# A change to a kernel

A Trainium2 kernel in raw Bass. Each change is traced through the code before it is run; then its result is given, and at the end why.

## The inputs

From the reference program:

~~~python
D_MODEL = 2048
BATCH = 1
SEQ = 512
DEPTH = 1
CHUNK = 64
ATT_HEADS = 16
ATT_KV_HEADS = 4
ATT_GROUP = ATT_HEADS // ATT_KV_HEADS
ATT_HEAD_DIM = 64
ATT_Q_WIDTH = ATT_HEADS * ATT_HEAD_DIM
ATT_KV_WIDTH = ATT_KV_HEADS * ATT_HEAD_DIM
WINDOW = 128
WINDOW_CHUNKS = WINDOW // CHUNK
HG_HEADS = 8
HG_KEY_DIM = 128
HG_VAL_DIM = 128
HG_K_WIDTH = HG_HEADS * HG_KEY_DIM
HG_V_WIDTH = HG_HEADS * HG_VAL_DIM
D_FF = 5504
CONV_WIDTH = 3
N_MOD = 6
EPS = 1e-6
IN_SPLIT_SIZES = (ATT_Q_WIDTH, ATT_KV_WIDTH, ATT_KV_WIDTH, HG_K_WIDTH, HG_K_WIDTH, HG_V_WIDTH, HG_V_WIDTH, D_MODEL, D_MODEL)
IN_WIDTH = ATT_Q_WIDTH + 2 * ATT_KV_WIDTH + 2 * HG_K_WIDTH + 2 * HG_V_WIDTH + 2 * D_MODEL
kernel_name = 'hybrid_swa_sink_hgrn2_convffn_block'
_drawn_inputs = setup_inputs
def setup_inputs(seed: int = 0) -> dict:
    key = jax.random.key(seed)
    ks = jax.random.split(key, 20)
    f32 = jnp.float32
    def dense(k, shape, fan_in):
        return jax.random.normal(k, shape, f32) * fan_in ** -0.5
    def gain(k, shape):
        return 1.0 + 0.02 * jax.random.normal(k, shape, f32)
    return {
        'x': jax.random.normal(ks[0], (BATCH, SEQ, D_MODEL), f32),
        'c': jax.random.normal(ks[1], (BATCH, D_MODEL), f32),
        'w_mod': dense(ks[2], (DEPTH, D_MODEL, N_MOD * D_MODEL), D_MODEL),
        'b_mod': 0.02 * jax.random.normal(ks[3], (DEPTH, N_MOD * D_MODEL), f32),
        'pre_mix_norm': gain(ks[4], (DEPTH, D_MODEL)),
        'w_in': dense(ks[5], (DEPTH, D_MODEL, IN_WIDTH), D_MODEL),
        'attn_sinks': jax.random.normal(ks[6], (DEPTH, ATT_HEADS), f32),
        'hg_lower_bounds': 0.1 * jax.random.normal(ks[7], (DEPTH + 1, HG_K_WIDTH), f32),
        'hg_out_norm': gain(ks[8], (DEPTH, HG_V_WIDTH)),
        'w_branch_a': dense(ks[9], (DEPTH, ATT_Q_WIDTH, D_MODEL), ATT_Q_WIDTH),
        'w_branch_b': dense(ks[10], (DEPTH, HG_V_WIDTH, D_MODEL), HG_V_WIDTH),
        'w_out': dense(ks[11], (DEPTH, D_MODEL, D_MODEL), D_MODEL),
        'post_mix_norm': gain(ks[12], (DEPTH, D_MODEL)),
        'pre_ffn_norm': gain(ks[13], (DEPTH, D_MODEL)),
        'w_ffn_up': dense(ks[14], (DEPTH, D_MODEL, 2 * D_FF), D_MODEL),
        'ffn_conv_w': dense(ks[15], (DEPTH, CONV_WIDTH, D_FF), CONV_WIDTH),
        'ffn_conv_b': 0.02 * jax.random.normal(ks[16], (DEPTH, D_FF), f32),
        'w_ffn_down': dense(ks[17], (DEPTH, D_FF, D_MODEL), D_FF),
        'post_ffn_norm': gain(ks[18], (DEPTH, D_MODEL)),
    }
def setup_inputs(seed=0):
    import zlib
    import numpy as np
    out = dict(_drawn_inputs(seed))
    spreads = {}
    factors = {'pre_mix_norm': 4.715,
     'hg_lower_bounds': 8.0,
     'hg_out_norm': 6.868,
     'post_mix_norm': 5.176,
     'pre_ffn_norm': 13.019,
     'ffn_conv_b': 44.198,
     'post_ffn_norm': 71.17}
    for name, (base, spread) in spreads.items():
        noise = np.random.default_rng([zlib.crc32(name.encode()), seed]).standard_normal(out[name].shape)
        drawn = base * np.exp(spread * noise) if base else spread * noise
        out[name] = jnp.asarray(drawn.astype(out[name].dtype))
    for name, factor in factors.items():
        out[name] = (out[name] * factor).astype(out[name].dtype)
    return out
~~~

## The kernel

This version passes the check below. Parts that the changes do not touch are left out, as marked.

~~~python
from contextlib import ExitStack
import numpy as np
import concourse.bass as bass
from concourse import mybir
F32 = mybir.dt.float32
F32R = mybir.dt.float32r
I32 = mybir.dt.int32
ALU = mybir.AluOpType
ACT = mybir.ActivationFunctionType
AX = mybir.AxisListType
ds = bass.ds
P = 128
T = 512
D = 2048
KT = D // P
# ... lines 16 to 25 left out
RAW = 4
SPL = 2
PIECE = 1024
# ... lines 29 to 35 left out
P2 = P1 + HEADS * HEAD_PIECES
PAIR_PIECES = 12
P3 = P2 + KT // 2 * PAIR_PIECES
P4 = P3 + 32
WHOLE = 3
CUT = FB - WHOLE
PS = P4 + 4 * WHOLE
P5 = PS + 7 * CUT
PAIRS = (FB - 1) // 2
# ... lines 45 to 52 stand in the diff
PAIR_MODS = 16
N1 = P1
N2 = N1 + HEADS * HEAD_PIECES
MODS_PAIRS = 6
NM = N2 + PAIR_PIECES - (PAIR_PIECES + PAIR_MODS)
N3 = N2 + KT // 2 * PAIR_PIECES + MODS_PAIRS * PAIR_MODS
MODS_LAST = MODS_HEAD + MODS_PAIRS * PAIR_MODS
SUMS_LAST = MODS_LAST // 8
N4 = N3 + 32
NS = N4 + 4 * WHOLE
N5 = NS + 4 * (CUT // 2)
H = T // 2
# ... lines 65 to 84 left out
def block_kernel(nc, x, c, w_mod, b_mod, pre_mix_norm, w_in, attn_sinks, hg_lower_bounds, hg_out_norm,
# ... lines 86 to 97 left out
    sum_scr = nc.dram_tensor("sum_scratch", [PAIRS, P, PIECE], F32, kind="Internal").ap()
    u_scr = nc.dram_tensor("u_scratch", [OP_GROUPS, P, 2, H], F32, kind="Internal").ap()
    x2_scr = nc.dram_tensor("x2_scratch", [TT, P, D], F32, kind="Internal").ap()
    with ExitStack() as ctx:
        sb = lambda name, shape, dt=F32: ctx.enter_context(nc.sbuf_tensor(name, shape, dt))
# ... lines 103 to 114 left out
        RH = layouts(
            64,
            [("h_hi", [P, KT, T], F32R), ("h_lo", [P, KT, T], F32R)],
            [("x_again", [P, TT, D], F32), ("gain1", [P, D], F32),
             ("out_hi", [P, 3, PIECE], F32R), ("out_lo", [P, 3, PIECE], F32R)],
            [("y2", [P, TT, D], F32), ("op_hi", [P, 2, 2, 2, H], F32R), ("op_lo", [P, 2, 2, 2, H], F32R),
             ("op_sum", [P, 2, 2, H], F32), ("raw_more", [P, 3, PIECE], F32)],
# ... lines 122 to 128 left out
        y2, op_hi, op_lo, op_sum, raw_more = (RH[2][n] for n in ("y2", "op_hi", "op_lo", "op_sum", "raw_more"))
        RO = layouts(
            96,
            [("x_in", [P, TT, D], F32), ("xT", [P, KT, T], F32), ("square_junk", [P, D], F32),
# ... lines 133 to 143 left out
            [("o_lo", [P, 2 * HEADS, T], F32R), ("o_hi", [P, 2 * HEADS, T], F32R), ("merged", [P, KT, T], F32)],
            [("y1", [P, TT, D], F32), ("m_hi", [P, KT, T], F32R), ("m_lo", [P, KT, T], F32R)],
            [("y1_kept", [P, TT, D], F32), ("x2_last", [P, D], F32),
             ("up_hi", [P, 2, PIECE], F32R), ("up_lo", [P, 2, PIECE], F32R)],
            [("act", [P, FB, T], F32), ("gain2", [P, D], F32), ("left_hi", [P, T], F32R)],
            [("kv_kept", [P, 12, 256], F32), ("start_hi", [P, 2, PIECE], F32R), ("start_lo", [P, 2, PIECE], F32R)],
            [(f"t{n}", [P, 8, T], F32R) for n in (1, 2, 3)]
            + [("y21", [P, 8, H], F32), ("y_top", [P, 2, 8, H], F32), ("y22", [P, 8, H], F32)],
            [("t_home", [P, 6, 8, H], F32R), ("raw_odd", [P, 4, PIECE], F32), ("sums", [P, 2, PIECE], F32),
# ... lines 153 to 159 stand in the diff
                      + [RO[0]["mods_low"][:, i] for i in range(4)])
        kvT, v_nat = RO[1]["kvT"], RO[1]["v_nat"]
        L = RO[2]
        o_raw, kcur, vcur, prob, probT = (L[n] for n in ("o_raw", "kcur", "vcur", "prob", "probT"))
        qa, iraw, qh, zf, gh, key, cum = (L[n] for n in ("qa", "iraw", "qh", "zf", "gh", "key", "cum"))
        ex, rx, vn, kdn, dif, eb, qb, S = (L[n] for n in ("ex", "rx", "vn", "kdn", "dif", "eb", "qb", "S"))
        state, xlev, lev_mask = (L[n] for n in ("state", "xlev", "lev_mask"))
        dist, band, bias_t = (L[n] for n in ("dist", "band", "bias_t"))
        gtmps = [kdn[:, 2 * i:2 * i + 2, :].rearrange("p a b -> p (a b)") for i in range(2)]
        o_lo, o_hi, merged = (RO[3][n] for n in ("o_lo", "o_hi", "merged"))
        y1, m_hi, m_lo = RO[4]["y1"], RO[4]["m_hi"], RO[4]["m_lo"]
        x2_last = RO[5]["x2_last"]
# ... lines 172 to 177 stand in the diff
        g2_in = [y1[:, t, 3 * 512:] for t in range(TT)]
        RW = layouts(
            16,
            [(f"raw{i}", [P, PIECE], F32) for i in range(RAW)],
            [("raw_below", [P, RAW - 1, PIECE], F32), ("first_hi", [P, 2, H], F32R), ("first_lo", [P, 2, H], F32R)])
        raw = [RW[0][f"raw{i}"] for i in range(RAW)]
        first_hi, first_lo = RW[1]["first_hi"], RW[1]["first_lo"]
        w_hi = [sb(f"w_hi{i}", [P, PIECE], F32R) for i in range(SPL)]
        w_lo = [sb(f"w_lo{i}", [P, PIECE], F32R) for i in range(SPL)]
        START_HI = w_hi + [RO[7]["start_hi"][:, i] for i in range(2)]
        START_LO = w_lo + [RO[7]["start_lo"][:, i] for i in range(2)]
        def w_pair(g, looped=0):
# ... lines 190 to 197 left out
            if P4 <= g < P4 + 2:
                return RO[5]["up_hi"][:, g - P4], RO[5]["up_lo"][:, g - P4]
# ... lines 200 to 209 left out
        RS = layouts(
            8,
            [("small", [P, 4, T], F32)],
            [("w_hi_third", [P, PIECE], F32R), ("w_lo_third", [P, PIECE], F32R)])
# ... lines 214 to 219 left out
        S_HI = w_hi + [RO[9]["s_hi2"], RO[9]["s_hi3"]]
        S_LO = w_lo + [RO[9]["s_lo2"], RO[9]["s_lo3"]]
# ... lines 222 to 229 left out
        a1 = sb("a1", [P, 2, KT])
# ... lines 231 to 235 left out
        st = sb("st", [P, 64])
# ... lines 237 to 266 left out
        landed = [sem(f"raw_landed{i}") for i in range(RAW)]
# ... lines 268 to 301 left out
        gain_landed, x3_landed = sem("gain_landed"), sem("x3_landed")
# ... lines 303 to 307 left out
        back_landed = sem("back_landed")
        down_landed, LANDED_0 = mod_landed[:SLOTS], 16 * (MODS_HEAD // MODS_IN)
        act_back, sum_stored, STORED_0 = g2_landed[:2], g2_landed[2:], 16 * KT
        u_stored, U_STORED_0 = [k_stored, v_stored], 8 * 16
        u_landed, U_LANDED_0 = x2_stored[:2], 16
        bank_done, DONE_0 = x_turned, KT
        bank_kept, KEPT_0 = xT_ready, KT
        quarter_step, QUARTER_0 = x2_rms, TT
        left_hi_ready, LEFT_HI_0 = x2_root, TT
        left_lo_ready, LEFT_LO_0 = vec_ready, 2
        down_sums, op_step = sem("down_sums"), sem("op_step")
        op_hi_ready, op_lo_ready = sem("op_hi_ready"), sem("op_lo_ready")
        bank_added, y_added, b_weighed = (sem(n) for n in ("bank_added", "y_added", "b_weighed"))
        out_ready, READY_0 = v_ready, 2
        y2_sq, SQ_0 = c_exp, 1
# ... lines 323 to 355 left out
        def cut_landed(eng, s, it, q):
            if s % 2 == 0:
                n = NS + 4 * (s // 2) + q
                eng.wait_ge(landed[n % RAW], 16 * (n // RAW + 1) + it * 16)
# ... lines 360 to 365 left out
        def cut_moving(p):
            t = [RO[8][f"t{n}"][:] for n in (1, 2, 3)]
# ... lines 368 to 374 left out
        def form_no(st, which, j):
            if st < 3:
                return 2 * PAIRS * st + 2 * j + which
            return 6 * PAIRS + 1 + j + (j >= LEFT_B_AT)
        LEFT_A, LEFT_B = 6 * PAIRS, 6 * PAIRS + 1 + LEFT_B_AT
        TAIL = PAIRS - KEPT
        def load_no(st, which, j):
# ... lines 382 to 385 left out
            return 7 * PAIRS + 1 + j + (j >= LEFT_B_AT)
        LEFT_LOADS = {LEFT_A: 7 * PAIRS, LEFT_B: 7 * PAIRS + 1 + LEFT_B_AT}
# ... lines 388 to 392 left out
        def sums_done(st, j, n=0):
# ... lines 394 to 398 left out
                return load_no(2, 1 + which, j), sums_done(2, j, which)
            if which == 1 - st:
                return load_no(st, 1, j), sums_done(st, j)
            return load_no(st, 0, j), 0
        def ring_no(f):
            return f - (f > LEFT_B)
        def is_kept(f):
            return f >= form_no(3, 0, TAIL)
        def form_pair(f):
# ... lines 408 to 414 stand in the diff
            return RING_HI[ring_no(f) % 3][:], RING_LO[ring_no(f) % 3][:]
        def group_of(j):
            return (j + 1) // 2
        def group_tiles(g):
            return (0, 1) if g == 0 else (2 * g - 1, 2)
        def op_no(st, which, g):
            return 2 * st * OP_GROUPS + (g if st == 3 else 2 * g + which) + 1
        def operand(st, which, g):
            if st == 0 and g == 0:
                return first_hi[:, which:which + 1, :], first_lo[:, which:which + 1, :]
            n = group_tiles(g)[1]
            par = (st * OP_GROUPS + g) % 2
            side = g // 2 % 2 if st == 3 else which
            return op_hi[:, side, par, 0:n, :], op_lo[:, side, par, 0:n, :]
        def op_free(eng, st, which, g):
            if st == 3:
                t, w, h = (2, g // 2, OP_GROUPS - 2 + g % 2) if g < 4 else (3, 0, g - 4)
                eng.wait_ge(multiplied, P5 + form_no(t, w, 2 * h) + 1)
                return
            n = st * OP_GROUPS + g - 2
            if n <= 0:
                eng.wait_ge(multiplied, P5)
                return
            t, h = divmod(n, OP_GROUPS)
            eng.wait_ge(multiplied, P5 + form_no(t, which, 2 * h) + 1)
        def op_step_no(st, g, n=0):
# ... lines 441 to 450 stand in the diff
            return act_t[:, k:k + n, half * H:half * H + H]
        def act_arrived(eng, g):
            if g:
                eng.wait_ge(act_back[g % 2], STORED_0 + 32 * ((g + 1) // 2))
        def op_source(st, which, g):
            n = group_tiles(g)[1]
            if st == 0 and which == 1:
                return first_sum[:].rearrange("p (k t) -> p k t", k=1) if g == 0 else op_sum[:, 0, 0:n, :]
            if st == 1:
                return op_sum[:, which, 0:n, :]
            if st == 2 and which == 0:
                return op_sum[:, g % 2, 0:n, :]
            return act_half(st >= 2, g, st == 2)
        def quarter(name, b):
            t0, c0 = {"a0": (0, 0), "a1": (2, 0), "b0": (0, PIECE), "b1": (2, PIECE)}[name]
            return y2[:, t0 + b // 2, c0 + (b % 2) * 512:c0 + (b % 2) * 512 + 512]
        def quarter_row(name, i):
            t0, c0 = {"a0": (0, 0), "a1": (2, 0), "b0": (0, PIECE), "b1": (2, PIECE)}[name]
            return y2[:, t0 + i, c0:c0 + PIECE]
        ENDS = {"p0": (0, form_no(0, 0, PAIRS - 1)), "p4": (3, form_no(0, 1, PAIRS - 1)), "p1": (6, form_no(1, 0, PAIRS - 1)),
                "p6": (9, form_no(1, 1, PAIRS - 1)), "p2": (12, form_no(2, 0, PAIRS - 1)), "p5": (15, None),
                "left1": (19, LEFT_B), "left0": (22, None), "p3": (26, None)}
        def bank_ready(eng, name, b):
            n, f = ENDS[name]
            if b < 3 or f is None:
                eng.wait_ge(bank_done, DONE_0 + n + b + 1)
# ... lines 477 to 492 left out
        def _(sp):
            last = [None] * RAW
            def load(n, it, kind, idx, idx_per, src, looped=()):
# ... lines 496 to 504 left out
                dst = raw[slot][:, PIECE - kt * src.shape[2]:].rearrange("p (k n) -> p k n", k=kt)
                sp.dma_start(dst, src).then_inc(landed[slot], 16)
# ... lines 507 to 601 left out
            def cut_load(s, it, q):
                half, part = {X11: (0, 0), X21: (0, 1), X22: (1, 1), X12: (1, 0)}[q]
                sem_ = landed[(NS + q) % RAW] if s % 2 == 0 else rows_landed[q]
# ... lines 605 to 616 left out
            def down_src(st, which, j):
# ... lines 618 to 620 left out
                return w_down_t[:, k_block(part, j), cols * PIECE:cols * PIECE + PIECE]
# ... lines 622 to 646 left out
            def left_load(f, cols):
                down_load(LEFT_LOADS[f], w_down_t[:, LEFT, cols * PIECE:cols * PIECE + PIECE])
            for st in range(4):
                if st == 3:
                    left_load(LEFT_A, 0)
                for j in range(PAIRS):
                    if st == 3 and j == LEFT_B_AT:
# ... lines 654 to 658 left out
            for i in range(TT + 1):
                r = ROW_ORDER[min(i, TT - 1)]
                n, cols = (2 * i + 2, slice(0, D)) if i < TT - 1 else (TT + i, slice((i - TT + 1) * PIECE, (i - TT + 2) * PIECE))
                sp.wait_ge(out_ready, READY_0 + n)
                sp.dma_start(out_rows[r][:, cols], y2[:, r, cols]).then_inc(out_stored, 16)
            sp.wait_ge(out_stored, OUT_0 + 16 * (TT + 1))
        def split_hi(act, g, n, it=0, gp=0, np_=0):
            act.wait_ge(landed[n % RAW], 16 * (n // RAW + 1) + it * (16 * (np_ // RAW)))
# ... lines 667 to 669 left out
        def split_lo(dve, g, n, it=0, gp=0):
            dve.wait_ge(hi_ready, g + 1 + it * gp)
            w_h, w_l = w_pair(g, gp)
            dve.tensor_tensor(w_l[:], raw[n % RAW][:], w_h[:].bitcast(F32), ALU.subtract).then_inc(lo_ready, 1)
# ... lines 674 to 676 left out
        def _(pe):
# ... lines 678 to 1075 left out
            def banks_free(st, which, b):
# ... lines 1077 to 1085 left out
                else:
                    pe.wait_ge(bank_added, b + 1)
            def four_banks(which, f, op, free=None, end=None):
                wh, wl = form_pair(f)
                ah, al = op
                for b in range(4):
# ... lines 1092 to 1096 left out
                    if end is not None and b < end:
                        mm.then_inc(bank_done, 1)
                if end != 4:
                    mm.then_inc(multiplied, 1)
            def down_step(st, which, j, opens=False, end=None):
                f, g = form_no(st, which, j), group_of(j)
                pe.wait_ge(lo_ready, P5 + f + 1)
                pe.wait_ge(op_lo_ready, max(2, op_no(st, which, g)))
                hi, lo = operand(st, which, g)
                k = j - group_tiles(g)[0]
# ... lines 1107 to 1118 left out
            for j in range(TAIL):
                if j == LEFT_B_AT:
                    pe.wait_ge(lo_ready, P5 + LEFT_B + 1)
                    four_banks(1, LEFT_B, left_half(1), lambda b: pe.wait_ge(bank_added, 4 + b + 1), 3)
                if j == LEFT_B_AGAIN:
                    four_banks(1, LEFT_B, left_half(0), lambda b: pe.wait_ge(bank_added, 8 + b + 1), 4)
                down_step(3, 0, j)
            def last_three(b, j):
# ... lines 1127 to 1129 left out
                k = j - group_tiles(group_of(j))[0]
                return three(DOWN_BANKS[0][b], (hi[:, k, t * P:t * P + P], lo[:, k, t * P:t * P + P]),
                             (wh[:, c * 512:c * 512 + 512], wl[:, c * 512:c * 512 + 512]), False, j == PAIRS - 1)
            for j in range(TAIL, PAIRS):
                pe.wait_ge(lo_ready, P5 + form_no(3, 0, j) + 1)
                pe.wait_ge(op_lo_ready, op_no(3, 0, group_of(j)))
                for b in range(2):
                    mm = last_three(b, j)
                    if j == PAIRS - 1:
                        mm.then_inc(bank_done, 1)
            for b in range(2, 4):
                for j in range(TAIL, PAIRS):
                    mm = last_three(b, j)
                mm.then_inc(bank_done, 1)
        @block.scalar
        def _(act):
# ... lines 1146 to 1158 left out
            A_(rms, ssq, ACT.Sqrt, scale=1.0 / D, bias=eps_c).then_inc(root_ready, 1)
            def modulate(kb):
# ... lines 1161 to 1163 left out
                A_(hx, xT[:, kb, :], ACT.Identity, scale=a1[:, 0, kb:kb + 1], bias=modc[:, MOD_SH1 + kb:MOD_SH1 + kb + 1]
# ... lines 1165 to 1390 left out
            for i in range(TT):
# ... lines 1392 to 1399 left out
                A_(rms[:, i:i + 1], ssq[:, i:i + 1], ACT.Sqrt, scale=1.0 / D, bias=eps_c).then_inc(root_ready, 1)
# ... lines 1401 to 1407 left out
                A_(rms2[:, i:i + 1], ssq2[:, i:i + 1], ACT.Sqrt, scale=1.0 / D, bias=eps_c).then_inc(x2_root, 1)
            def keep_y(kb):
                act.wait_ge(h2x, kb + 1)
                if kb < 8:
                    act.copy(RO[8]["y_top"][:, :, kb, :], small[:, kb % 4, :].rearrange("p (h t) -> p h t", h=2)).then_inc(hh_ready, 1)
                else:
                    act.copy(y_raw[22][:, kb - 8, :], small[:, kb % 4, H:T]).then_inc(hh_ready, 1)
            for kb in range(KT):
# ... lines 1416 to 1419 left out
                A_(small[:, kb % 4, :], TURN6[kb % 6], ACT.Identity, scale=a1[:, 1, kb:kb + 1],
# ... lines 1421 to 1436 left out
            for it in range(1, WHOLE):
                for k in range(4):
# ... lines 1439 to 1444 left out
                    if it == 2 and k < 3:
                        half_hi(k + 1, RO[8][("t3", "t1", "t2")[k]][:, :, 0:H])
# ... lines 1447 to 1483 left out
            def up_cut(s, it=0, first=False, final=False):
# ... lines 1485 to 1498 left out
                    cut_hi(s + 1, it, 0)
                    cut_hi(s + 1, it, 1)
                    cut_hi(s + 1, it, 2)
                first_tap(s, it)
                if final:
                    form_hi(0, 0, 1)
                    op_groups_hi(0, 1)
                    form_hi(0, 1, 1)
# ... lines 1507 to 1513 stand in the diff
                elif f < 3:
                    act.wait_ge(multiplied, cut_piece(CUT - 1, 3 + f) + 1)
                else:
                    if f == 5:
                        act.wait_ge(act_ready, FB)
                    n = ring_no(f) - 3
                    act.wait_ge(multiplied, P5 + n + (n >= LEFT_B) + 1)
            def form_hi(st, which, j):
# ... lines 1522 to 1533 left out
            def first_op_hi(which):
# ... lines 1535 to 1537 left out
                else:
                    act.wait_ge(op_step, 1)
                act.copy(operand(0, which, 0)[0], op_source(0, which, 0)).then_inc(op_hi_ready, 1)
            def op_group_hi(st, which, g):
                if st == 1:
                    act.wait_ge(op_step, op_step_no(1, g, which))
                elif st == 0 and which == 1:
                    act.wait_ge(op_step, op_step_no(0, g))
                elif st == 2 and which == 0:
                    act.wait_ge(u_landed[g % 2], U_LANDED_0 + 16 * ((OP_GROUPS + 1 - g % 2) // 2 + g // 2 + 1))
# ... lines 1548 to 1550 left out
                act.copy(operand(st, which, g)[0], op_source(st, which, g)).then_inc(op_hi_ready, 1)
# ... lines 1552 to 1555 left out
            def keep_banks(name, b0, b1):
                for b in range(b0, b1):
# ... lines 1558 to 1560 left out
                    else:
                        q, bank = {"p0": ("a0", 0), "p4": ("b1", 1), "p1": ("a1", 0)}[name]
                        act.copy(quarter(q, b), DOWN_BANKS[bank][b]).then_inc(bank_kept, 1)
            def square_row(n, name, i, col):
                act.wait_ge(y2_sq, SQ_0 + n)
                A_(op_sum.rearrange("p a b c -> p (a b c)"), quarter_row(name, i), ACT.Square,
                   accum_out=ssg[:, col:col + 1]).then_inc(y2_sq, 1)
            def y_rms(n):
                i = ROW_ORDER[n]
                act.wait_ge(y_sum, TT + n + 1)
                A_(rms[:, i:i + 1], ssq[:, i:i + 1], ACT.Sqrt, scale=1.0 / D, bias=eps_c).then_inc(root_ready, 1)
# ... lines 1572 to 1584 left out
            for st in range(4):
                if st == 3:
                    left_form_hi(LEFT_A)
                for j in range(PAIRS):
                    if st == 3 and j == LEFT_B_AT:
# ... lines 1590 to 1594 left out
                    if st and j == 0:
                        if st == 2:
                            act.wait_ge(op_step, op_step_no(1, OP_GROUPS - 1, 1))
                        if st == 3:
                            act.wait_ge(op_lo_ready, op_no(1, 1, OP_GROUPS - 1))
                        keep_banks(("p0", "p1", "p2")[st - 1], 0, 4)
                        if st == 1:
                            keep_banks("p4", 0, 4)
                        op_groups_hi(st, 1)
                    elif j and j % 2 == 0 and j < PAIRS - 1:
                        op_groups_hi(st, j // 2 + 1)
                    elif j == PAIRS - 1 and st < 3:
                        op_groups_hi(st + 1, 0)
# ... lines 1608 to 1626 stand in the diff
                    act.wait_ge(y2_sq, SQ_0 + 6 + 2 * i + part)
                    A_(op_sum[:, 0].rearrange("p a b -> p (a b)"), y2[:, i, part * 512:part * 512 + 512], ACT.Square,
                       accum_out=ssg[:, 4 * i + part:4 * i + part + 1]).then_inc(y2_sq, 1)
                y_rms(2 + i)
        @block.vector
        def _(dve):
            chain = [0]
            def link(ins):
                chain[0] += 1
# ... lines 1636 to 1646 left out
            def take_vectors():
# ... lines 1648 to 1654 left out
                TTe(lbc[:, 0, :], l0, lbc[:, 2, :], ALU.subtract)
                TTe(lbc[:, 1, :], l1, lbc[:, 2, :], ALU.subtract).then_inc(bounds_in, 1)
# ... lines 1657 to 1672 left out
            def mod_half(dst, op_no, n, half, kt, it=0, per=0, rawper=0):
                if half == 0:
                    dve.wait_ge(landed[n % RAW], 16 * (n // RAW + 1) + it * (16 * (rawper // RAW)))
# ... lines 1676 to 1678 left out
                dve.wait_ge(mod_ops, op_no + it * per)
# ... lines 1680 to 1687 left out
            def h_low(kb):
                dve.wait_ge(hh_ready, kb + 1)
                TTe(h_lo[:, kb, :], small[:, 2 + kb % 2, :], h_hi[:, kb, :].bitcast(F32), ALU.subtract).then_inc(h_ready, 1)
            def columns(ch):
# ... lines 1692 to 1695 left out
                STT(a1[:, 0, 4 * ch:4 * ch + 4], modc[:, MOD_SC1 + 4 * ch:MOD_SC1 + 4 * ch + 4], 1.0,
# ... lines 1697 to 1762 left out
            def diff(u, v):
                slot = dif[:, u % 2, :]
                if u == 0:
                    dve.wait_ge(E["o_ready"], v - 1)
                    c3, d3 = cum[:].rearrange("p (n q) -> p n q", q=CHUNK), slot.rearrange("p (n q) -> p n q", q=CHUNK)
                    return TTe(d3, c3[:, :, CHUNK - 1:CHUNK].to_broadcast([P, NCH, CHUNK]), c3, ALU.subtract
# ... lines 1769 to 1776 left out
                TTe(dv[:, :, 0, :], ref, cv[:, :, 0, :], ALU.subtract)
                TTe(dv[:, :, 1, :], cv[:, :, 1, :], ref, ALU.subtract).then_inc(dif_ready, 1)
# ... lines 1779 to 1961 left out
            def o_low(j0):
                for j in range(j0, j0 + HEADS):
                    dve.wait_ge(o_hi_ready, j + 1)
                    TTe(o_lo[:, j, :], o_raw[:, j, :], o_hi[:, j, :].bitcast(F32), ALU.subtract).then_inc(o_split, 1)
# ... lines 1966 to 1978 left out
            STT(a1[:, 1, :], modc[:, MOD_SC2:MOD_SC2 + KT], 1.0, pre_ffn_c, ALU.add, ALU.mult).then_inc(y1_out, 1)
# ... lines 1980 to 1982 left out
            for kb in range(KT):
# ... lines 1984 to 1989 left out
                TTe(m_lo[:, kb, :], merged[:, kb, :], m_hi[:, kb, :].bitcast(F32), ALU.subtract).then_inc(m_split, 1)
# ... lines 1991 to 2017 left out
            for i in range(3, 32):
# ... lines 2019 to 2021 left out
                if i in (9, 17, 25):
                    if i == 9:
                        dve.wait_ge(gain_landed, 16)
# ... lines 2025 to 2055 left out
            for kb in range(KT + 1):
# ... lines 2057 to 2059 left out
                if kb:
                    j = kb - 1
                    dve.wait_ge(h2h, j + 1)
                    TTe(h2_lo[:, j], small[:, j % 4, :].rearrange("p (h t) -> p h t", h=2), h2_hi[:, j].bitcast(F32), ALU.subtract
# ... lines 2064 to 2068 left out
            def half_step(n):
                if n == 0:
                    TTe(y_raw[21], h2_hi[:, 8:16, 0].bitcast(F32), h2_lo[:, 8:16, 0].bitcast(F32), ALU.add).then_inc(t_step, 1)
                else:
# ... lines 2073 to 2076 left out
                    if n < 3:
                        TTe(y_raw[o], y_raw[i0], y_raw[i1], ALU.subtract).then_inc(t_step, 1)
                    else:
                        STT(y_raw[o], y_raw[i0], -1.0, y_raw[i1], ALU.mult, ALU.subtract).then_inc(t_step, 1)
            def half_lo(n, hi, lo):
                dve.wait_ge(hh_ready, 2 * KT + n)
                TTe(lo, y_raw[(12, 11, 22, 21)[n - 1]], hi.bitcast(F32), ALU.subtract).then_inc(h_ready, 1)
# ... lines 2084 to 2091 left out
            for it in range(1, WHOLE):
                for k in range(4):
# ... lines 2094 to 2103 left out
                    else:
                        n = (3, 1, 2)[k - 1]
                        half_lo(k, RO[8][f"t{n}"][:, :, 0:H], RO[8][f"t{n}"][:, :, H:T])
            def cut_lo(s, it, p):
                g = cut_piece(s, p)
                dve.wait_ge(hi_ready, g + 1 + it * 14)
                TTe(S_LO[S_PAIR[p]][:], cut_source(s, p), S_HI[S_PAIR[p]][:].bitcast(F32), ALU.subtract).then_inc(lo_ready, 1)
# ... lines 2111 to 2215 left out
            def form_lo(st, which, j):
# ... lines 2217 to 2219 left out
                TTe(lo, down_raw(form_source(st, which, j)[0]), hi.bitcast(F32), ALU.subtract).then_inc(lo_ready, 1)
            def left_form_lo(f):
                dve.wait_ge(hi_ready, P5 + f + 1)
                hi, lo = form_pair(f)
                TTe(lo, down_raw(LEFT_LOADS[f]), hi.bitcast(F32), ALU.subtract).then_inc(lo_ready, 1)
            def first_op_sum():
                dve.wait_ge(act_ready, FB - 1)
                TTe(op_source(0, 1, 0), act_half(1, 0, 1), act_half(0, 0, 1), ALU.subtract).then_inc(op_step, 1)
            def first_op_lo(which):
                dve.wait_ge(op_hi_ready, which + 1)
                hi, lo = operand(0, which, 0)
                TTe(lo, op_source(0, which, 0), hi.bitcast(F32), ALU.subtract).then_inc(op_lo_ready, 1)
            def op_group_sum(st, g):
                n = group_tiles(g)[1]
                y11, y12, y21, y22 = (act_half(part, g, half) for part, half in ((0, 0), (0, 1), (1, 0), (1, 1)))
                if st == 0:
                    act_arrived(dve, g)
                    if g == 1:
                        dve.wait_ge(multiplied, P5)
                    else:
                        dve.wait_ge(op_lo_ready, op_no(0, 1, g - 1))
                    if g == 2:
                        dve.wait_ge(op_step, op_step_no(0, 1, 1))
                    TTe(op_sum[:, 0, 0:n, :], y22, y12, ALU.subtract).then_inc(op_step, 1)
                    if g > 1:
                        op_group_u(g)
                if st == 1:
# ... lines 2247 to 2260 stand in the diff
                TTe(lo, op_source(st, which, g), hi.bitcast(F32), ALU.subtract).then_inc(op_lo_ready, 1)
            def op_groups_lo(st, g):
                op_group_lo(st, 0, g)
                if st < 3:
                    op_group_lo(st, 1, g)
            def add_bank(name, bank, dst, old, b, op=ALU.add):
                bank_ready(dve, name, b)
                if op == ALU.add:
                    TTe(quarter(dst, b), DOWN_BANKS[bank][b], quarter(old, b), ALU.add).then_inc(bank_added, 1)
                else:
                    TTe(quarter(dst, b), quarter(old, b), DOWN_BANKS[bank][b], op).then_inc(bank_added, 1)
            def add_row(name, i, other, op=ALU.add):
                TTe(quarter_row(name, i), quarter_row(name, i), other, op).then_inc(quarter_step, 1)
            def weigh_row(name, i):
                y = quarter_row(name, i)
                if name[0] == "a":
                    TTe(y, y, gain2[:, 0:PIECE], ALU.mult).then_inc(b_weighed, 1)
                else:
                    STT(y, y, -1.0, gain2[:, PIECE:D], ALU.mult, ALU.mult).then_inc(b_weighed, 1)
            def sum_row(i, lo, n):
                dve.wait_ge(y2_sq, SQ_0 + n)
                dve.tensor_reduce(ssq[:, i:i + 1], ssg[:, 4 * i + lo:4 * i + 3], AX.X, ALU.add).then_inc(y_sum, 1)
            def root_of(n):
                i = ROW_ORDER[n]
                dve.wait_ge(root_ready, 6 + n)
                link(dve.reciprocal(rms[:, i:i + 1], rms[:, i:i + 1]))
            def finish_half(i, half, y):
                cols = slice(half * PIECE, half * PIECE + PIECE)
                STT(y2[:, i, cols], y, rms[:, i:i + 1], x2_again[:, i, cols], ALU.mult, ALU.add).then_inc(out_ready, 1)
            def third_stage(j):
                def less_second(name, i):
                    dve.wait_ge(quarter_step, QUARTER_0 + 3 + i)
                    add_row(name, i, second[:, i, :], ALU.subtract)
                if j in (0, 1):
# ... lines 2295 to 2341 stand in the diff
            half_lo(4, h2_hi[:, 0:8, 1], h2_lo[:, 0:8, 1])
            cut_lo(0, 0, 1)
            cut_lo(0, 0, 2)
            up_cut(0, first=True)
            up_cut(1)
            with dve.Fori(1, CUT // 2 - 1) as it:
                for s in range(2):
                    up_cut(s, it)
            up_cut(CUT - 2)
# ... lines 2351 to 2363 left out
            for st in range(4):
                if st == 3:
                    left_form_lo(LEFT_A)
                for j in range(PAIRS):
                    if st == 3 and j == LEFT_B_AT:
# ... lines 2369 to 2379 left out
                    if j == 0 and st == 2:
                        for b in range(4):
                            dve.wait_ge(bank_kept, KEPT_0 + 4 + b + 1)
                            add_bank("p6", 1, "b0", "b1", b)
# ... lines 2384 to 2391 left out
                        op_group_sum(st, j // 2 + 2)
                    elif j == PAIRS - 2 and st < 3:
                        op_group_sum(st + 1, 0)
                    if st == 1 and j == 3:
                        dve.wait_ge(left_hi_ready, LEFT_HI_0 + 1)
                        TTe(left_lo[:], act_t[:, LEFT, :], left_hi[:].bitcast(F32), ALU.subtract).then_inc(left_lo_ready, 1)
                    if st == 2 and j in (3, 4):
                        dve.wait_ge(bank_kept, KEPT_0 + 12)
                        dve.wait_ge(bank_added, 4)
# ... lines 2401 to 2410 stand in the diff
                dve.wait_ge(y_added, b + 1)
                if b == 0:
                    dve.wait_ge(op_lo_ready, op_no(3, 0, OP_GROUPS - 1))
                i, c = divmod(b, 2)
                TTe(weighed_row[:, i, c * 512:c * 512 + 512], quarter("a0", b), gain2[:, c * 512:c * 512 + 512],
                    ALU.mult).then_inc(b_weighed, 1)
                if c:
# ... lines 2418 to 2426 stand in the diff
            finish_half(0, 1, quarter_row("b0", 0))
            root_of(3)
            dve.wait_ge(b_weighed, 10)
            finish_half(1, 0, weighed_row[:, 1, :])
            finish_half(1, 1, quarter_row("b0", 1))
        @block.gpsimd
        def _(pool):
            cnt = [0]
            def link(ins):
# ... lines 2436 to 2490 left out
            pool.dma_start(gain1[:], row(0)).then_inc(gain_landed, 16)
# ... lines 2492 to 2534 left out
                pool.wait_ge(act_stored[i], 16 * (ACT_HOME // 2))
            def store_sum(j):
                pool.wait_ge(down_sums, sums_done(1, j))
                if j >= 2:
                    pool.wait_ge(sum_stored[j % 2], STORED_0 + 16 * (j // 2))
                pool.dma_start(sum_scr[j], down_raw(load_no(1, 1, j))).then_inc(sum_stored[j % 2], 16)
            def store_u(g):
                n = group_tiles(g)[1]
# ... lines 2543 to 2558 stand in the diff
                for part in range(2):
                    k = k_block(part, 2 * g - 1)
                    pool.dma_start(act_t[:, k:k + 2, :], act_scr[k:k + 2].rearrange("n p t -> p n t")).then_inc(act_back[g % 2], 16)
            for g in range(1, OP_GROUPS):
                if g == 1:
                    pool.wait_ge(lo_ready, cut_piece(CUT - 1, 6) + 1)
                elif g == 3:
                    pool.wait_ge(multiplied, P5)
                    pool.wait_ge(lo_ready, P5 + form_no(0, 1, 1) + 1)
                elif g >= 4:
                    pool.wait_ge(op_lo_ready, op_no(0, 1, g - 3))
                bring_act(g)
                if g == 2:
                    store_u(0)
                    store_u(1)
                elif g >= 4:
                    store_u(g - 2)
            for g in range(OP_GROUPS - 2, OP_GROUPS):
# ... lines 2577 to 2595 stand in the diff
        'w_branch_a', 'w_branch_b', 'w_out', 'post_mix_norm', 'pre_ffn_norm', 'w_ffn_up', 'ffn_conv_w',
        'ffn_conv_b', 'w_ffn_down', 'post_ffn_norm']
def kernel(**inputs):
    import numpy as np
    import concourse.bacc as bacc
    from concourse.bass_utils import run_bass_kernel_spmd
    nc = bacc.Bacc("TRN2", target_bir_lowering=False, num_devices=1)
    arrays, args = {}, []
    for name in _INS:
# ... lines 2605 to 2607 left out
    args.append(nc.dram_tensor("out_0_dram", (1, T, D), F32, kind="ExternalOutput").ap())
# ... lines 2609 to 2611 left out
~~~

## The check

Each version is built for the chip and then run in the instruction-level simulator with its race detector on. The run must end, and the outputs must be finite and agree with the reference within bounds. A version can fail by a data race, a semaphore race, a deadlock, NaN or inf, wrong values, a read of memory that it has not written, or a refusal by the build. The simulator fills memory that was never written with NaN and refuses most reads of bytes that still belong to an earlier tile.

## Change 1, to the kernel above

~~~diff
--- before.py
+++ after.py
@@ -45,8 +45,8 @@
 LEFT = FB - 1
 KEPT = 4
 SLOTS = 7
-LEFT_B_AT = 7
-LEFT_B_AGAIN = 12
+LEFT_B_AT = 3
+LEFT_B_AGAIN = 6
 OP_GROUPS = PAIRS // 2 + 1
 ROW_ORDER = (2, 3, 0, 1)
 MODS_HEAD = 64
@@ -153,7 +153,8 @@
              ("s_hi2", [P, PIECE], F32R), ("s_lo2", [P, PIECE], F32R), ("act_ring", [P, 3, T], F32),
              ("s_hi3", [P, PIECE], F32R), ("s_lo3", [P, PIECE], F32R), ("gelu_out", [P, T], F32)],
             [("x2_again", [P, TT, D], F32), ("kept_hi", [P, KEPT, PIECE], F32R), ("second", [P, 2, PIECE], F32),
-             ("kept_lo", [P, KEPT, PIECE], F32R), ("weighed_row", [P, 2, PIECE], F32)])
+             ("kept_lo", [P, KEPT, PIECE], F32R), ("weighed_row", [P, 2, PIECE], F32)],
+            [("x2_row0", [P, D], F32), ("left_b", [P, 2, PIECE], F32R)])
         x_in, xT, square_junk, vec_rows = (RO[0][n] for n in ("x_in", "xT", "square_junk", "vec_rows"))
         partial = RO[0]["partial"]
         MODS_SLOTS = ([RH[3]["mods_hi"][:, i] for i in range(2)] + [RH[3]["mods_lo"][:, i] for i in range(2)]
@@ -172,6 +173,7 @@
         act_t, gain2, left_hi = RO[6]["act"], RO[6]["gain2"], RO[6]["left_hi"]
         kept_hi, kept_lo, x2_again, second, weighed_row = (
             RO[10][n] for n in ("kept_hi", "kept_lo", "x2_again", "second", "weighed_row"))
+        left_b_hi, left_b_lo = RO[11]["left_b"][:, 0, :], RO[11]["left_b"][:, 1, :]
         y_raw = {11: RO[8]["y_top"][:, 0], 12: RO[8]["y_top"][:, 1], 21: RO[8]["y21"][:], 22: RO[8]["y22"][:]}
         raw_odd, w_sums, gelu_out = RO[9]["raw_odd"], RO[9]["sums"], RO[9]["gelu_out"]
         g2_sums = x_again[:, TT - 1, :]
@@ -408,7 +410,7 @@
             if f == 2:
                 return S_HI[2][:], S_LO[2][:]
             if f == LEFT_B:
-                return kept_hi[:, 0, :], kept_hi[:, 1, :]
+                return left_b_hi, left_b_lo
             if is_kept(f):
                 i = f - form_no(3, 0, TAIL)
                 return kept_hi[:, i, :], kept_lo[:, i, :]
@@ -441,10 +443,9 @@
             if st == 0:
                 return (g + 2 * n if g < 2 else 2 * g + n) + 1
             return 2 * OP_GROUPS + 2 * g + n + 1
-        def u_made(g):
-            return y2[:, 2 + g % 2, 0:512].rearrange("p (k t) -> p k t", k=2)[:, 0:group_tiles(g)[1], :]
-        def u_again(g):
-            return y2[:, 2 + g % 2, 512:1024].rearrange("p (k t) -> p k t", k=2)[:, 0:group_tiles(g)[1], :]
+        def u_place(g):
+            c = g // 2 % 2 * 512
+            return y2[:, 2 + g % 2, c:c + 512].rearrange("p (k t) -> p k t", k=2)[:, 0:group_tiles(g)[1], :]
         def act_half(part, g, half):
             j, n = group_tiles(g)
             k = k_block(part, j)
@@ -1507,7 +1508,7 @@
                     gelu_cut(s, it)
             def form_slot_free(f):
                 if f == LEFT_B:
-                    act.wait_ge(op_lo_ready, op_no(3, 0, 4))
+                    act.wait_ge(op_lo_ready, op_no(1, 1, OP_GROUPS - 1))
                 elif is_kept(f):
                     act.wait_ge(op_lo_ready, op_no(3, 0, group_of(TAIL - 1)))
                     bank_ready(act, "left0", 3)
@@ -1608,19 +1609,18 @@
                     if st == 1 and j == 3:
                         act.wait_ge(act_ready, FB)
                         act.copy(left_hi[:], act_t[:, LEFT, :]).then_inc(left_hi_ready, 1)
-                    if st == 3 and j in (8, 10):
-                        i = (j - 8) // 2
-                        act.wait_ge(quarter_step, QUARTER_0 + 7 + 2 * i)
-                        square_row(i, "a1", i, 4 * (i + 2) + 1)
-                    if st == 3 and j in (13, 14):
-                        act.wait_ge(bank_added, 8 + 2 * (j - 13) + 2)
-                        square_row(j - 11, "b1", j - 13, 4 * (j - 11) + 2)
-                    if st == 3 and j == 17:
+                    if st == 3 and j in (8, 9):
+                        act.wait_ge(bank_added, 8 + 2 * (j - 8) + 2)
+                        square_row(j - 8, "b1", j - 8, 4 * (j - 6) + 2)
+                    if st == 3 and j in (10, 11):
+                        act.wait_ge(quarter_step, QUARTER_0 + j - 1)
+                        square_row(j - 8, "a1", j - 10, 4 * (j - 8) + 1)
+                    if st == 3 and j in (12, 13):
+                        act.wait_ge(bank_added, 12 + 2 * (j - 12) + 2)
+                        square_row(j - 8, "b0", j - 12, 4 * (j - 12) + 2)
+                    if st == 3 and j == 15:
                         y_rms(0)
                         y_rms(1)
-            for i in range(2):
-                act.wait_ge(bank_added, 12 + 2 * i + 2)
-                square_row(4 + i, "b0", i, 4 * i + 2)
             for i in range(2):
                 for part in range(2):
                     act.wait_ge(y_added, 2 * i + part + 1)
@@ -2247,14 +2247,14 @@
                     dve.wait_ge(op_lo_ready, op_no(1, 1, g - 1) if g else op_no(0, 1, OP_GROUPS - 1))
                     TTe(op_sum[:, 0, 0:n, :], y11, y12, ALU.subtract).then_inc(op_step, 1)
                     dve.wait_ge(u_landed[g % 2], U_LANDED_0 + 16 * (g // 2 + 1))
-                    TTe(op_sum[:, 1, 0:n, :], u_again(g), y21, ALU.subtract).then_inc(op_step, 1)
+                    TTe(op_sum[:, 1, 0:n, :], u_place(g), y21, ALU.subtract).then_inc(op_step, 1)
             def op_group_u(g):
                 dve.wait_ge(op_step, op_step_no(0, g))
-                if g > 1:
-                    dve.wait_ge(u_stored[g % 2], U_STORED_0 + 16 * (g // 2))
+                if g > 3:
+                    dve.wait_ge(u_stored[g % 2], U_STORED_0 + 16 * (g // 2 - 1))
                 elif g == 0:
                     dve.wait_ge(multiplied, P5)
-                TTe(u_made(g), op_source(0, 1, g), act_half(0, g, 0), ALU.add).then_inc(op_step, 1)
+                TTe(u_place(g), op_source(0, 1, g), act_half(0, g, 0), ALU.add).then_inc(op_step, 1)
             def op_group_lo(st, which, g):
                 dve.wait_ge(op_hi_ready, op_no(st, which, g))
                 hi, lo = operand(st, which, g)
@@ -2295,47 +2295,47 @@
                     dve.wait_ge(bank_kept, KEPT_0 + 12 + 2 * j + 2)
                     TTe(second[:, j, :], second[:, j, :], quarter_row("a0", j), ALU.subtract).then_inc(quarter_step, 1)
                 if j in (2, 3):
-                    less_second("b1", j - 2)
-                if j in (4, 5):
                     dve.wait_ge(bank_kept, KEPT_0 + 12)
-                    dve.wait_ge(quarter_step, QUARTER_0 + 2)
-                    for b in (2 * j - 8, 2 * j - 7):
+                    for b in (2 * j - 4, 2 * j - 3):
                         add_bank("p5", 1, "a1", "a1", b)
-                if j in (6, 8):
-                    dve.wait_ge(bank_added, 4 + (j - 6) + 2)
-                    less_second("a1", (j - 6) // 2)
-                if j in (6, 9):
-                    less_second("b0", (j - 6) // 3)
-                if j in (11, 12):
+                if j in (3, 4):
+                    less_second("b1", j - 3)
+                if j in (5, 7):
+                    less_second("b0", (j - 5) // 2)
+                if j in (6, 7):
                     dve.wait_ge(quarter_step, QUARTER_0 + 6)
-                    for b in (2 * j - 22, 2 * j - 21):
+                    for b in (2 * j - 12, 2 * j - 11):
                         add_bank("left1", 1, "b1", "b1", b, ALU.subtract)
-                if j in (10, 13):
-                    if j == 10:
-                        dve.wait_ge(gain_landed, 32)
-                    i = (j - 10) // 3
-                    dve.wait_ge(y2_sq, SQ_0 + 1 + i)
+                if j in (8, 9):
+                    dve.wait_ge(bank_added, 4 + 2 * (j - 8) + 2)
+                    less_second("a1", j - 8)
+                if j in (9, 10):
+                    dve.wait_ge(quarter_step, QUARTER_0 + 8)
+                    for b in (2 * j - 18, 2 * j - 17):
+                        add_bank("left0", 1, "b0", "b0", b, ALU.subtract)
+                if j == 11:
+                    dve.wait_ge(gain_landed, 32)
+                    for i in range(2):
+                        dve.wait_ge(y2_sq, SQ_0 + 1 + i)
+                        weigh_row("b1", i)
+                if j in (12, 13):
+                    i = j - 12
+                    dve.wait_ge(y2_sq, SQ_0 + 3 + i)
                     weigh_row("a1", i)
+                    sum_row(2 + i, 1, 3 + i)
                 if j in (14, 15):
-                    dve.wait_ge(y2_sq, SQ_0 + j - 11)
-                    weigh_row("b1", j - 14)
-                    sum_row(j - 12, 1, j - 11)
-                if j in (16, 17):
-                    dve.wait_ge(quarter_step, QUARTER_0 + 10)
-                    for b in (2 * j - 32, 2 * j - 31):
-                        add_bank("left0", 1, "b0", "b0", b, ALU.subtract)
-                if j == 18:
-                    root_of(0)
-                    dve.wait_ge(back_landed, 64)
-                    dve.wait_ge(b_weighed, 1)
-                    finish_half(2, 0, quarter_row("a1", 0))
-                if j == 19:
-                    dve.wait_ge(b_weighed, 3)
-                    finish_half(2, 1, quarter_row("b1", 0))
-                if j == 20:
-                    root_of(1)
-                    dve.wait_ge(b_weighed, 4)
-                    finish_half(3, 0, quarter_row("a1", 1))
+                    i = j - 14
+                    dve.wait_ge(y2_sq, SQ_0 + 5 + i)
+                    weigh_row("b0", i)
+                if j in (17, 19):
+                    n = (j - 17) // 2
+                    root_of(n)
+                    dve.wait_ge(back_landed, 32)
+                    dve.wait_ge(b_weighed, 3 + n)
+                    finish_half(2 + n, 0, quarter_row("a1", n))
+                if j in (18, 20):
+                    n = (j - 18) // 2
+                    finish_half(2 + n, 1, quarter_row("b1", n))
             w_sum(0, 0, 1)
             cut_lo(0, 0, 0)
             w_sum(0, 0, 2)
@@ -2401,10 +2401,6 @@
                         add_row("b1", j - 3, quarter_row("a1", j - 3))
                     if st == 3:
                         third_stage(j)
-            for i in range(2):
-                dve.wait_ge(bank_added, 12 + 2 * i + 2)
-                dve.wait_ge(y2_sq, SQ_0 + 5 + i)
-                weigh_row("b0", i)
             def finish_last(b):
                 bank_ready(dve, "p3", b)
                 TTe(quarter("a0", b), DOWN_BANKS[0][b], quarter("a0", b), ALU.add).then_inc(y_added, 1)
@@ -2418,9 +2414,9 @@
                     sum_row(i, 0, 6 + 2 * i + 2)
             finish_last(0)
             finish_last(1)
-            finish_half(3, 1, quarter_row("b1", 1))
             finish_last(2)
             root_of(2)
+            dve.wait_ge(back_landed, 64)
             dve.wait_ge(b_weighed, 9)
             finish_half(0, 0, weighed_row[:, 0, :])
             finish_last(3)
@@ -2543,16 +2539,16 @@
                 pool.wait_ge(op_step, op_step_no(0, g, 1))
                 if g >= 2:
                     pool.wait_ge(u_stored[g % 2], U_STORED_0 + 16 * (g // 2))
-                pool.dma_start(u_scr[g][:, 0:n, :], u_made(g)).then_inc(u_stored[g % 2], 16)
+                pool.dma_start(u_scr[g][:, 0:n, :], u_place(g)).then_inc(u_stored[g % 2], 16)
             def load_u(st, g):
                 n = group_tiles(g)[1]
-                pool.wait_ge(u_stored[g % 2], U_STORED_0 + 16 * (g // 2 + 1))
-                if g >= 2:
-                    if st == 1:
-                        pool.wait_ge(op_step, op_step_no(1, g - 2, 1))
-                    else:
-                        pool.wait_ge(op_lo_ready, op_no(2, 0, g - 2))
-                pool.dma_start((u_again(g), op_sum[:, g % 2, 0:n, :])[st - 1], u_scr[g][:, 0:n, :]).then_inc(u_landed[g % 2], 16)
+                over = max(n for n in range(OP_GROUPS) if n % 4 == g % 4) if st == 1 else g
+                pool.wait_ge(u_stored[over % 2], U_STORED_0 + 16 * (over // 2 + 1))
+                if st == 1 and g >= 4:
+                    pool.wait_ge(op_step, op_step_no(1, g - 4, 1))
+                if st == 2 and g >= 2:
+                    pool.wait_ge(op_lo_ready, op_no(2, 0, g - 2))
+                pool.dma_start((u_place(g), op_sum[:, g % 2, 0:n, :])[st - 1], u_scr[g][:, 0:n, :]).then_inc(u_landed[g % 2], 16)
             def bring_act(g):
                 if g >= 3:
                     act_arrived(pool, g - 2)
@@ -2577,19 +2573,21 @@
                 store_u(g)
             for i in range(TT):
                 pool.wait_ge(x2_stored[i], 16)
-            load_u(1, 0)
-            load_u(1, 1)
+            for g in range(4):
+                load_u(1, g)
             pool.wait_ge(grow_stored, 32)
             pool.dma_start(gain2[:], row(1)).then_inc(gain_landed, 16)
             for j in range(PAIRS):
                 store_sum(j)
-                if j % 2 == 0 and j // 2 + 2 < OP_GROUPS:
-                    load_u(1, j // 2 + 2)
+                if j % 2 == 0 and j // 2 + 4 < OP_GROUPS:
+                    load_u(1, j // 2 + 4)
             pool.wait_ge(op_lo_ready, op_no(1, 1, OP_GROUPS - 1))
             for g in range(OP_GROUPS):
                 load_u(2, g)
             pool.wait_ge(op_lo_ready, op_no(3, 0, 0))
             for i in ROW_ORDER:
+                if i == 1:
+                    pool.wait_ge(bank_done, DONE_0 + ENDS["left0"][0] + 4)
                 pool.dma_start(x2_again[:, i, :], x2_scr[i]).then_inc(back_landed, 16)
             pool.wait_ge(back_landed, 64)
 _INS = ['x', 'c', 'w_mod', 'b_mod', 'pre_mix_norm', 'w_in', 'attn_sinks', 'hg_lower_bounds', 'hg_out_norm',
~~~

### Trace

1. Hunks in order.
 - `LEFT_B_AT` 7→3, `LEFT_B_AGAIN` 12→6.
 - RO gets a twelfth layout: `x2_row0` (8 KiB) and `left_b` (8 KiB). The form pair of `LEFT_B` moves there.
 - `u_made`/`u_again` become `u_place`, four places in y2 rows 2 and 3.
 - `form_slot_free(LEFT_B)` waits on `op_lo_ready` for (1,1,10).
 - ACT squares are reordered (`y2_sq`, `ssg`, `op_sum`).
 - `op_group_sum`/`op_group_u` use `u_place`, with a weaker `u_stored` wait.
 - `third_stage` is reordered (`bank_added`, `quarter_step`, `b_weighed`), and its `back_landed` wait falls to 32.
 - The tail loses the b0 weighing and gets `back_landed` 64.
 - `store_u`/`load_u` are rewritten, four loads are issued up front, and x2_again row 1 waits on `bank_done`.

2. Constants. FB=43, PAIRS=21, OP_GROUPS=11, TAIL=17. LEFT_A=126, LEFT_B=130. `form_no(3,0,2)`=129 and `form_no(3,0,3)`=131, so the numbering stays dense. For f=131, `ring_no`=130 and n=127, so the wait is P5+128, the multiply of form 127. Consistent.

3. Does `left_b` fit, and does it collide? It lies at 8 to 16 KiB of RO, inside the 96 KiB, over x2_again row 1. In the act layout that is tiles 4 to 7. `k_block` is left out, so which tiles these are is not printed. The ACT's p2 keep at stage 3 j=0 also waits on `op_no(1,1,OP_GROUPS - 1)`, which suggests the same release rule, but this stays partly open. Row 1 is loaded last in `ROW_ORDER` and only after `bank_done` reaches DONE_0+26. The last readers of `left_b` are the left0 multiplies with `end` 4, counted 23 to 26, and that wait closes the reload.

4. Can the earlier LEFT_B deadlock? PE at j=3 wants `bank_added` 5 to 8. DVE adds p5 at j=2 (b=0,1) and j=3 (b=2,3), after its LEFT_B low half. For its slot, the ACT's LEFT_B form needs only an old `op_lo_ready`, and form 131 needs form 127. PE at j=6 wants `bank_added` 9 to 12, from DVE j=6 and j=7. DVE at j=7 needs form 135: ring 134, n=131, wait P5+133, which is form 132 (PE j=4). That is before PE's stop, so no cycle.

5. Counts in `third_stage`. `quarter_step` is 2 after stage 2 and 3,4 for `second`. b1 gives 5,6 (j=3,4), b0 gives 7,8 (j=5,7) and a1 gives 9,10 (j=8,9). The left1 adds wait for 6 and the left0 adds for 8. ACT at j=10,11 waits `QUARTER_0 + j - 1`, that is 9 and 10. All match.
 The removed `QUARTER_0 + 2` wait guarded p5's write of a1 against the DVE's own earlier reads. `bank_ready(dve, "p5", b)` needs PE work whose `lo_ready` came from DVE instructions after those reads. DVE is a strict FIFO, so the chain covers them.

6. Squares and sums. n runs 0,1 (b1, columns 10,14), 2,3 (a1, 9,13), 4,5 (b0, 2,6). DVE waits 1,2 at j=11, 3,4 at j=12,13 and 5,6 at j=14,15. `sum_row(2,1,3)` reads columns 9 and 10, both written by count 3. ACT's `y_rms` at j=15 follows DVE j=12,13. `b_weighed`: b1 1,2; a1 3,4; b0 5,6; finishing a1 waits for 3+n. Sound.

7. `u_place` as storage. Group g takes row 2+g%2 and half (g//2)%2, so groups g and g-4 share a place. `op_group_u(4)` waits `u_stored[0]` ≥ U_STORED_0+16, the store of group 0; `op_group_u(10)` waits +64, through group 6. `store_u(g)` still waits for store g-2 before issuing, so these counts have one meaning. Stage 1 loads: g=0 gives over=8 and wait +80; g=1 gives 9; g=2 gives 10 and +96; g=3 gives 7. Each waits for the last store out of its place. `load_u(1,4)` waits for the DVE's `op_step` of (1,0,1). The bytes are protected.

8. What do the loads increment? Still `.then_inc(u_landed[g % 2], 16)`, two semaphores for four places. The new front loop `for g in range(4): load_u(1, g)` runs when the waits just before it have all been met: every store is complete. For st=1 and g<4 there is no `op_step` wait. Pool therefore issues loads 0, 1, 2, 3 back to back, so loads 0 and 2 are in flight on `u_landed[0]`, and 1 and 3 on `u_landed[1]`.

9. What do the readers wait for? `dve.wait_ge(u_landed[g % 2], U_LANDED_0 + 16 * (g // 2 + 1))`. For g=0 that is U_LANDED_0+16. Does anything make those 16 increments be load 0's? The removed branch did: `load_u(1,2)` waited on `op_step_no(1, 0, 1)`, an instruction that itself followed the wait on load 0. The new branch only looks back four groups. The Trainium skill's DMA page says that a DMA's 16 increments come from engines finishing independently, that two DMAs in flight on one semaphore let a wait pass before the first has landed, and that sharing a queue does not order completions. With load 0 at 10 and load 2 at 6, the wait passes and DVE reads an incomplete `u_place(0)`.

10. Middle and last trips. `load_u(1,4)` is issued at j=0 after `op_step` (1,0,1), which says nothing of load 2; the group 2 wait at +32 can be met by increments of load 4. `load_u(1,10)` at j=12 waits on group 6. The pattern holds at the start of stage 1. In stage 2, `load_u(2,g)` keeps its g-2 wait.

11. Is there a second such place? Pool issues x2_again rows 2, 3 and 0 without waits between them, all incrementing `back_landed`. DVE at j=17 now waits for 32 where it waited for 64. Row 0's increments can stand in for missing ones of rows 2 or 3. Only row 1 is held back, by `bank_done`. This is the same fault, met later.

12. Weighing. Slots, counts, banks and progress trace cleanly, apart from the unseen `k_block`. The first stage 1 `u_landed` waits can be met by increments of two different DMAs, and no printed line orders them; `back_landed` at 32 repeats it in stage 3. The dependent read of `u_place` is a data race as a consequence, but the ambiguous wait comes first. The forecast is a semaphore race on `u_landed`.

Verdict before the run: it fails with a semaphore race (chance of passing: 5 in 100).

### Result

The version failed with a semaphore race.

~~~text
SemaphoreRace: DVE (I-14081) waits for semaphore $236 x2_stored0 >= 32, which can be met by Pool (I-15165) (incremented it to 32) and also by Pool (I-15169) (incremented it to 48): on hardware the wait may pass after either.
~~~

## Trying a fix

Step 9 found it: `$236 x2_stored0` is `u_landed[0]`; the DVE's wait for 32 means load 0 (`I-15165`), while load 2 (`I-15169`, to 48) is unordered. Each load must follow its parity's previous landing. Step 11's `back_landed` slip needs the same before row 0.

~~~diff
--- before.py
+++ after.py
@@ -2545,4 +2545,6 @@
                 over = max(n for n in range(OP_GROUPS) if n % 4 == g % 4) if st == 1 else g
                 pool.wait_ge(u_stored[over % 2], U_STORED_0 + 16 * (over // 2 + 1))
+                if st == 1 and g >= 2:
+                    pool.wait_ge(u_landed[g % 2], U_LANDED_0 + 16 * (g // 2))
                 if st == 1 and g >= 4:
                     pool.wait_ge(op_step, op_step_no(1, g - 4, 1))
@@ -2587,4 +2589,6 @@
             pool.wait_ge(op_lo_ready, op_no(3, 0, 0))
             for i in ROW_ORDER:
+                if i == 0:
+                    pool.wait_ge(back_landed, 32)
                 if i == 1:
                     pool.wait_ge(bank_done, DONE_0 + ENDS["left0"][0] + 4)
~~~

Load g is issued only after load g-2 has landed, so its increment follows those counted by the DVE's wait; the waits run from 32 to 96. Row 0 likewise follows the 32 of rows 2 and 3. Pool waits only for DMAs already issued, so no cycle appears, and all four places stay. The main risk is a fault hidden until now: act tiles under `left_b`, or the removed `QUARTER_0 + 2` wait. Chance of passing: 80 in 100.

The patched version passed the check.

The run confirms both added waits together; neither was tested alone, and the patched version was not run on a chip. The patch cures the fault and keeps the four places and the DVE's wait of 32. It gives up the overlap of two `u_landed` loads of one parity, and of row 0 with rows 2 and 3. "Each load must follow its parity's previous landing" is too strong: a semaphore per place would also serve.

## Why change 1 failed

The deciding rule stands on the Trainium skill's DMA page: a DMA's engines finish independently, so two DMAs in flight on one semaphore can fill a wait together. Before the change, `load_u(1, g)` with g >= 2 waited for `op_step_no(1, g - 2, 1)`, which the DVE reaches only after its wait on load g-2; `back_landed` was awaited at 64, the sum of all four loads. A chip could read a partly landed `u_place(0)`.

The trace in hindsight. The forecast was right. Steps 8 and 9 decided it.

Step 8 is false in "every store is complete". `load_u(1, 0)` waits for `u_stored[0]` at +80, the store of group 8; stores 9 and 10 may still be outstanding. Loads 0 to 3 wait for groups 8, 9, 10 and 7. So "back to back" is also too strong: waits for stores 9 and 10 stand between the loads, though no wait for a landed load does. The finding does not depend on it.

Step 7's "The bytes are protected" is too strong for change 1. `load_u(1, 4)` follows the DVE's read of `u_place(0)`, but the wait before that read may pass early, so load 4 may be issued while load 0 is still writing the same place.

Step 10's later pair, loads 2 and 4, is not in the message. Where the DVE makes the sums that `store_sum(j)` waits for is left out, so the printed lines do not show how far it has come when Pool issues load 4.

Step 11's second fault is real by the same rule, though the message does not report it. The patched version keeps the wait for 32 and makes row 0's load follow the landing of rows 2 and 3.

Step 3 left `k_block` open. The patched version keeps `left_b` and its release wait and passes, which settles that doubt for the simulator.

To carry over. When a change prefetches more DMAs onto an unchanged set of semaphores, check for each wait that every increment it does not count is ordered after the wait itself or after all the increments that it counts. Freeing more buffer places does not supply that order, and a wait lowered to a partial count needs the same check.
